# A change to a kernel

A Trainium2 kernel in Tile for eight cores. Each change is traced through the code before it is run; then its result is given, and at the end why.

## The inputs

From the reference program:

~~~python
D_MODEL = 1024
BATCH = 1
SEQ = 512
DEPTH = 2
CHUNK = 64
N_A = DEPTH - DEPTH // 2
N_B = DEPTH // 2
EPS = 1e-6
DN_HEADS = 8
DN_HEAD_DIM = 128
DN_W = DN_HEADS * DN_HEAD_DIM
DN_CONV = 4
SW_Q_HEADS = 16
SW_KV_HEADS = 2
SW_HEAD_DIM = 64
SW_W = SW_Q_HEADS * SW_HEAD_DIM
SW_KV_W = SW_KV_HEADS * SW_HEAD_DIM
WINDOW = 128
WINDOW_CHUNKS = WINDOW // CHUNK
MEM_LEN = 256
MEM_HEADS = 4
MEM_HEAD_DIM = 128
MEM_W = MEM_HEADS * MEM_HEAD_DIM
D_FF = -(-8 * D_MODEL // (3 * 256)) * 256
A_IN = 4 * DN_W + 2 * DN_HEADS + MEM_W
A_OUT = DN_W + MEM_W
B_IN = SW_W + MEM_W
B_OUT = SW_W + MEM_W
kernel_name = 'yoco_gated_deltanet_swa_sink_alibi_memory'
~~~

The reference program's inputs, by name, type and shape, before any split over the cores:

~~~text
x: bfloat16 [1, 512, 1024]
mem: bfloat16 [1, 256, 1024]
a_norm: bfloat16 [1, 1024]
a_w_in: bfloat16 [1, 1024, 4624]
a_conv: bfloat16 [1, 4, 3072]
a_A_log: bfloat16 [1, 8]
a_dt_bias: bfloat16 [1, 8]
a_out_norm: bfloat16 [1, 128]
a_w_out: bfloat16 [1, 1536, 1024]
kv_norm: bfloat16 [1024]
w_kv: bfloat16 [1024, 256]
k_norm: bfloat16 [64]
b_norm: bfloat16 [1, 1024]
b_w_in: bfloat16 [1, 1024, 1536]
b_q_norm: bfloat16 [1, 64]
b_sinks: bfloat16 [1, 16]
b_w_out: bfloat16 [1, 1536, 1024]
mem_norm: bfloat16 [2, 1024]
w_mem_kv: bfloat16 [2, 1024, 1024]
mem_q_norm: bfloat16 [2, 128]
mem_k_norm: bfloat16 [2, 128]
ffn_norm: bfloat16 [2, 1024]
w_gate_up: bfloat16 [2, 1024, 5632]
w_down: bfloat16 [2, 2816, 1024]
~~~

## The kernel

This version passes the check below. Parts that the changes do not touch are left out, as marked.

~~~python
from concourse import mybir
import concourse.bass as bass
AF = mybir.ActivationFunctionType
ALU = mybir.AluOpType
AX = mybir.AxisListType
BF = mybir.dt.bfloat16
HF = mybir.dt.float16
F32 = mybir.dt.float32
I32 = mybir.dt.int32
ENGINES = {mybir.EngineType.Activation, mybir.EngineType.SP, mybir.EngineType.PE, mybir.EngineType.DVE,
           mybir.EngineType.Pool}
GROUPS = [list(range(8))]
EPS = 1e-6
NL = "natural_log_exp_and_others"
ET_SET = "exp_and_others"
CORES = ("core_a", "core_b", "hbm")
KO = (0, 1, 4, 5, 2, 3, 6, 7)
AG2 = "R p f -> S p R f"
AG3 = "R p k f -> S p k R f"
A2A = "R p S f -> S p R f"
def input_shard_spec():
    return {
        "x": (None, CORES, None),
        "w_mem_kv": (None, None, CORES),
        "w_down": (None, CORES, None),
        "a_A_log": (None, CORES),
        "a_dt_bias": (None, CORES),
    }
def kernel(tc, ins, outs):
    nc = tc.nc
    with tc.sbuf_pool(name="sb", bufs=1) as pool, tc.psum_pool(name="pp", bufs=8) as pp:
        with tc.manual_schedule(engines=ENGINES):
            _body(tc, nc, pool, pp, ins, outs[0])
def _body(tc, nc, pool, pp, ins, out):
    V, S, PE, G, SP = nc.vector, nc.scalar, nc.tensor, nc.gpsimd, nc.sync
    count = [0]
    cur_pool = [pool]
    F5 = ("f5", 4)
    G1 = ("g1", 4)
    TAGS = {"hall": 6, "xall": ("hall", 6), "part": ("hall", 6), "rx": ("hall", 6),
            "w4": 4, "wproj": 4, "wgu": 1, "wdn": 1, "wout": 1,
            "xrow": 2, "hT": 3, "BT": 6, "X": 4, "XT": 4, "Y": 4,
            "junk": 2, "hb": 2, "ffna": 3, "ffnt": F5, "ffnu": F5,
            "bqr": F5, "bqln": F5, "kTt": F5, "qTt": F5, "vTt": F5, "zTt": F5, "kln": F5, "kr": F5, "Gm": F5,
            "dg": F5, "mj": 1,
            "lr": 2, "rz": 2, "so": 2, "ge": 1,
            "kraw": G1, "kg": G1, "ksq": G1, "db": G1, "sqk": G1, "W0": G1, "kst": G1, "ETr": G1, "vst": G1, "wn": G1, "un": G1, "R": G1,
            "mqsq": 1, "mqn": 1, "mqT": 1, "mpe": 1, "mpn": 1, "mpT": 1, "mo": 2}
    MAIN = {"hall", "xall", "part", "rx", "w4", "wproj", "wgu", "wdn", "wout", "xrow", "hT", "junk", "hb",
            "mqsq", "mqn", "mqT", "mpe", "mpn", "mpT", "mo", "mqss", "mqln", "mqrs", "mnm", "msm", "mrc", "ss", "ln", "rs"}
    def sb(shape, dt=BF, name=None, main=False):
        count[0] += 1
        kw = {}
        if name in TAGS:
            v = TAGS[name]
            kw = dict(tag=v[0], bufs=v[1]) if isinstance(v, tuple) else dict(tag=name, bufs=v)
        p = pool if main or name in MAIN else cur_pool[0]
        return p.tile(list(shape), dt, name="%s_%d" % (name or "t", count[0]), **kw)
    def mb(shape, dt=BF, name=None):
        return sb(shape, dt, name, main=True)
    class Scope:
        def __init__(self, name):
            self.cm = tc.sbuf_pool(name=name, bufs=1)
            cur_pool[0] = self.cm.__enter__()
        def close(self):
            self.cm.__exit__(None, None, None)
            cur_pool[0] = pool
    def ps(shape, dt=F32):
        return pp.tile(list(shape), dt, name="bank", tag="bank")
    def act(out_, in_, func, **kw):
        return S.activation(out_, in_, func, **kw)
    def exchange(pieces, kind, pattern, between=None):
        with tc.collective(replica_groups=GROUPS, shared_outs=[o for o, _ in pieces], sems=len(pieces)) as cc:
            incs = []
            for sem, (o, i) in zip(cc.sems, pieces):
                if callable(i):
                    i = i()
                incs.append(cc.remote_dma_broadcast_einops(o, i, remote_sem=sem, **{kind: pattern}))
            if between is not None:
                between()
            for sem, inc, (o, _) in zip(cc.sems, incs, pieces):
                cc.wait_inc(sem, inc, acquire=[o])
    def gate(dst, src):
        G.tensor_copy(dst, src)
# ... lines 85 to 87 left out
    S.dma_start(out=x0[64:128, :], in_=xin[:, 512:1024])
    vecA = sb([8, 128], BF, "vecA")
    S.dma_start(out=vecA[:], in_=ins["a_norm"][0].rearrange("(k c) -> k c", c=128))
    S.preload_act_table_set(NL)
    pid_sp = SP.partition_id()
    pid_v = V.partition_id()
    vecs = [sb([40, 128], BF, "vecB"), sb([64, 128], BF, "vecC"), sb([16, 128], BF, "vecD")]
    rows = {}
    r0 = [0, 0, 0]
    def vec(b, key, src, n, eng=SP):
        eng.dma_start(out=vecs[b][r0[b]:r0[b] + n, :], in_=src)
        rows[key] = (b, r0[b])
        r0[b] += n
# ... lines 101 to 104 left out
    SP.dma_start(out=wba[:], in_=win[:, :, 4096:4112])
    wproj = [sb([128, 8, 128], BF, "wproj") for _ in range(4)]
    wk, wq, wv, wz = wproj
    def load_proj(w, j):
        SP.dma_start(out=w[:], in_=win[:, :, bass.ds(pid_sp * 128 + j * 1024, 128)])
    mem = sb([128, 2, 1024], BF, "w4")
    SP.dma_start(out=mem[:], in_=ins["mem"][0].rearrange("(t p) d -> p t d", p=128))
    wmem = sb([128, 2, 8, 128], BF, "w4")
    for i in range(2):
        SP.dma_start(out=wmem[:, i, :, :], in_=ins["w_mem_kv"][i].rearrange("(k p) n -> p k n", p=128))
    for j in range(3):
        vec(0, "conv%d" % j, ins["a_conv"][0][:, bass.ds(pid_sp * 128 + j * 1024, 128)], 4)
    vec(0, "mk", ins["mem_k_norm"][:, :], 2)
    alog = sb([128, 2], BF, "alog")
# ... lines 119 to 125 left out
    V.tensor_tensor(out=xr[:], in0=ii[:], in1=jj[:], op=ALU.bitwise_xor)
# ... lines 127 to 129 left out
    V.tensor_tensor(out=dif[:], in0=ii[:], in1=jj[:], op=ALU.subtract)
# ... lines 131 to 133 left out
    def pool_pow(o, i, e):
        G.tensor_tensor(out=o, in0=i, in1=pows[:, e:e + 1].to_broadcast([128, i.shape[-1]]), op=ALU.pow)
# ... lines 136 to 141 left out
    pairsum = mb([128, 128], F32, "pairsum")
    V.scalar_tensor_tensor(pairsum[:], xrf[:], 64.0, ident32[:], ALU.is_equal, ALU.add)
    epst = mb([128, 1], F32, "epst")
    V.memset(epst[:], EPS)
# ... lines 146 to 150 left out
    G.memset(warmt[:], 0.0)
    def warm(n, cols=512):
        p = ps([128, 512])
        for i in range(n):
            PE.matmul(p[:, 0:cols], lhsT=warmt[:, 0:128], rhs=warmt[:, 0:cols], start=True, stop=True)
    def halves(t):
        return [t[:, 0:256], t[:, 256:512]]
    def row_norm(xs, fill=0):
        ss = sb([128, 2], F32, "ss")
        for a in range(2):
            junk = sb([128, 256], BF, "junk")
            act(junk[:], xs[a], AF.Square, accum_out=ss[:, a:a + 1])
        p = ps([128, 1])
        for a in range(2):
            PE.matmul(p[:], lhsT=pairsum[:], rhs=ss[:, a:a + 1], start=(a == 0), stop=(a == 1))
        if fill:
            warm(fill)
        ln = sb([128, 1], F32, "ln")
        act(ln[:], p[:], AF.Ln, scale=1.0 / 1024.0, bias=epst[:])
        rs = sb([128, 1], F32, "rs")
        act(rs[:], ln[:], AF.Exp, scale=-0.5)
        pts = []
        for a in range(2):
            hb = sb([128, 256], HF, "hb")
            V.tensor_scalar(hb[:], xs[a], rs[:], None, ALU.mult)
            pt = ps([128, 2, 128], HF)
            for j in range(2):
                PE.transpose(pt[:, j, :], hb[:, j * 128:(j + 1) * 128], identh[:])
            pts.append(pt)
        return pts
    def add_halves(o, p, x):
        for a in range(2):
            V.tensor_tensor(out=halves(o)[a], in0=halves(p)[a], in1=halves(x)[a], op=ALU.add)
    def kpos(k):
        return (k % 4) // 2 * 4 + k // 4 * 2 + k % 2
    def gain_out(pts, g):
        h = sb([128, 8, 64], HF, "hT")
        gv = g.rearrange("p (h a b) -> p a b h", h=2, a=2)
        for a in range(2):
            V.tensor_tensor(
                out=h[:, a * 4:(a + 1) * 4, :].rearrange("p (h b) q -> p b h q", h=2),
                in0=pts[a][:].rearrange("p b (h q) -> p b h q", h=2),
                in1=gv[:, a].unsqueeze(3).to_broadcast([128, 2, 2, 64]), op=ALU.mult)
        return h
    def gather(h, between=None):
        a = [sb([128, 4, 512], HF, "hall") for _ in range(2)]
        exchange([(a[n][:].rearrange("p k (r f) -> p k r f", r=8), h[:, n * 4:n * 4 + 4, :]) for n in range(2)],
                 "repeat", AG3, between)
        return lambda k: a[kpos(k) // 4][:, kpos(k) % 4, :]
    ones32 = mb([128, 128], F32, "ones32")
    V.memset(ones32[:], 1.0)
# ... lines 202 to 214 left out
    def level_consts(ls):
        for l in ls:
            ge = sb([128, 128], F32, "ge")
            V.tensor_scalar(ge[:], xm[:], float(2 ** l), None, ALU.is_ge)
            m = mb([128, 128], HF, "lmask")
            V.scalar_tensor_tensor(m[:], xm[:], float(2 ** (l + 1)), ge[:], ALU.is_lt, ALU.mult)
            lmask.append(m)
# ... lines 222 to 228 left out
    def load_cols(b):
        p = ps([128, r0[b]], BF)
        PE.transpose(p[:], vecs[b][0:r0[b], :], identb[0:r0[b], 0:r0[b]])
        vcs[b] = mb([128, r0[b]], F32, "vc")
        V.tensor_copy(vcs[b][:], p[:])
    def col(key, n=1, off=0):
        b, r = rows[key]
        return vcs[b][:, r + off:r + off + n]
    scope = Scope("a")
    load_cols(2)
    dconv = mb([128, 12, 128], BF, "dconv")
    xpads = []
    memT = sb([128, 8, 256], BF, "w4")
    wmg = sb([128, 2, 8, 128], HF, "w4")
    mss = sb([128, 2], F32, "mss")
    mrs = sb([128, 2], F32, "mrs")
# ... lines 245 to 266 left out
        V.tensor_tensor(out=mevb[:], in0=onesb[:].unsqueeze(1).to_broadcast([128, 2, 128]),
                        in1=mev[:].unsqueeze(2).to_broadcast([128, 2, 128]), op=ALU.mult)
# ... lines 269 to 288 left out
    def mem_keys():
        kraw, kg, ksq = pkh
        pks = ps([128, 2, 256])
        for i in range(2):
            PE.matmul(pks[:, i, :], lhsT=ones128[:], rhs=ksq[:, i, :], start=True, stop=False)
            for t in range(2):
                PE.matmul(pks[:, i, t * 128:(t + 1) * 128], lhsT=mevb[:, t, :], rhs=identb[:], start=False, stop=(t == 1))
        kln = sb([128, 2, 256], F32, "kln")
        act(kln[:], pks[:], AF.Ln)
        kr = sb([128, 2, 256], F32, "kr")
        act(kr[:], kln[:], AF.Exp, scale=-0.5)
        kr_.append(kr)
    def mem_keys2():
        kraw, kg, ksq = pkh
        pv = ps([128, 2, 2, 128], HF)
        for i in range(2):
            for t in range(2):
                PE.transpose(pv[:, i, t, :], kraw[:, i, t * 128:(t + 1) * 128], identh[:])
        for i in range(2):
            act(kg[:, i, :], kraw[:, i, :], AF.Copy, scale=col("mk", 1, i))
        G.tensor_tensor(out=kvsel[:, 0, :, :], in0=kg[:], in1=kr_[0][:], op=ALU.mult)
        return pv
    def mem_values(pv):
        for t in range(2):
            act(kvsel[:, 1, :, t * 128:(t + 1) * 128], pv[:, :, t, :], AF.Copy, scale=mrs[:, t:t + 1])
    def mem_send():
        kvmine = sb([128, 2, 256], HF, "kvmine")
        V.tensor_copy(kvmine[:].unsqueeze(1), kvsel[:, bass.ds(pid_v // 4, 1), :, :])
        exchange([(mkv[:].rearrange("p r i c -> p r (i c)"), kvmine[:].rearrange("p i c -> p (i c)"))], "repeat", AG2,
                 lambda: load_rest(kvmine[0:1, 0, 0:1]))
    pkh, kr_ = [], []
    hall = gather(h0, during_gather)
# ... lines 321 to 339 left out
    for e in range(2):
        SP.dma_start(out=sinkb[e * 64:(e + 1) * 64, :], in_=ins["b_sinks"][:, e * 8:(e + 1) * 8].to_broadcast([64, 8]))
    def load_ffn(i, after=None):
        w = sb([128, 2, 8, 352], BF, "wgu")
        if after is not None:
            gate(w[0:1, 0, 0, 0:1], after)
        src = ins["w_gate_up"][i].rearrange("(k p) n -> p k n", p=128)
        for g in range(2):
            SP.dma_start(out=w[:, g, :, :], in_=src[:, :, bass.ds(pid_sp * 352 + g * 2816, 352)])
        d = sb([128, 3, 1024], BF, "wdn")
        if after is None:
            load_down(i, d)
        return w, d
    def load_down(i, d):
        SP.dma_start(out=d[:, 0:2, :], in_=ins["w_down"][i][0:256, :].rearrange("(k p) n -> p k n", p=128))
        SP.dma_start(out=d[0:96, 2, :], in_=ins["w_down"][i][256:352, :])
    wout, ffnw, wqb = [], [], []
    wkv = mb([128, 8, 256], BF, "wkv")
    winb = ins["b_w_in"][0].rearrange("(k p) n -> p k n", p=128)
    def load_rest(after):
        w = sb([128, 12, 1024], BF, "wout")
        wout.append(w)
        gate(w[0:1, 8, 0:1], after)
        src = ins["a_w_out"][0].rearrange("(k p) n -> p k n", p=128)
        for a in (2, 0, 1):
            SP.dma_start(out=w[:, a * 4:(a + 1) * 4, :], in_=src[:, a * 4:(a + 1) * 4, :])
        ffnw.append(load_ffn(0))
        SP.dma_start(out=wkv[:], in_=ins["w_kv"][:, :].rearrange("(k p) n -> p k n", p=128))
    mkv = mb([128, 8, 2, 256], HF, "mkv")
    def bc4(t):
        return t.unsqueeze(2).to_broadcast([128, 4, 128])
    def c4(t):
        return t.rearrange("p (c i) -> p c i", c=4)
    def rep4(t):
        return t.unsqueeze(1).to_broadcast([128, 4, 128])
    def project(w, p=None, part=(0, 8)):
        p = ps([128, 512]) if p is None else p
        for n in range(*part):
            k = KO[n]
            PE.matmul(p[:], lhsT=w[:, k, :], rhs=hall(k), start=(n == 0), stop=(n == 7))
        return p
    def silu_tanh(p, name):
        t = sb([128, 512], F32, name + "t")
        act(t[:], p[:], AF.Tanh, scale=0.5)
        return t
    def silu2(p, name, t=None):
        t = silu_tanh(p, name) if t is None else t
        o = sb([128, 512], HF, name)
        V.scalar_tensor_tensor(o[:], t[:], 1.0, p[:], ALU.add, ALU.mult)
        return o
    def conv(j, xp, pc=None, taps=(0, 4)):
        pc = ps([128, 512]) if pc is None else pc
        for tap in range(*taps):
            PE.matmul(pc[:], lhsT=dconv[:, j * 4 + tap, :], rhs=xp[:, tap:tap + 512], start=(tap == 0), stop=(tap == 3))
        return pc
    pba = ps([128, 4, 16])
    for t in range(4):
        for k in range(8):
            PE.matmul(pba[:, t, :], lhsT=hall(k)[:, t * 128:(t + 1) * 128], rhs=wba[:, k, :],
                      start=(k == 0), stop=(k == 7))
    ta = sb([128, 4, 1], F32, "ta")
    V.tensor_scalar(ta[:], pba[:, :, bass.ds(pid_v + 8, 1)], alog[:, 1:2], None, ALU.add)
    az = sb([128, 4], F32, "az")
    V.scalar_tensor_tensor(az[:], ta[:, :, 0], -1.0, ta[:, :, 0], ALU.mult, ALU.max)
    tb = sb([128, 4, 1], F32, "tb")
    V.tensor_copy(tb[:], pba[:, :, bass.ds(pid_v, 1)])
    expa = sb([128, 1], F32, "expa")
    act(expa[:], alog[:, 0:1], AF.Exp)
# ... lines 408 to 416 left out
    gr = sb([128, 4], F32, "gr")
    V.scalar_tensor_tensor(gr[:], ta[:, :, 0], 0.0, la[:], ALU.max, ALU.add)
    V.tensor_scalar(gr[:], gr[:], expa[:], -1.0, ALU.mult, ALU.mult)
    V.tensor_scalar(eb[:], eb[:], 1.0, None, ALU.add)
    beta = sb([128, 4], F32, "beta")
    V.reciprocal(beta[:], eb[:])
# ... lines 423 to 428 left out
    V.tensor_tensor(out=dg[:], in0=rep4(ident32[:]), in1=bc4(gc[:]), op=ALU.mult)
# ... lines 430 to 434 left out
    V.tensor_tensor(out=db[:], in0=rep4(identh[:]), in1=bc4(beta[:]), op=ALU.mult)
# ... lines 436 to 445 left out
    def hs(h):
        return slice(h * 256, h * 256 + 256)
    def cs(h):
        return slice(2 * h, 2 * h + 2)
    for h in range(2):
        for tap in range(4):
# ... lines 452 to 454 left out
    for h in range(2):
        kTt = sb([128, 256], F32, "kTt")
        act(kTt[:], pcks[h][:], AF.Tanh, scale=0.5)
        V.scalar_tensor_tensor(kT[:, hs(h)], kTt[:], 1.0, pcks[h][:], ALU.add, ALU.mult)
        V.tensor_tensor(out=sqk[:, hs(h)], in0=kT[:, hs(h)], in1=kT[:, hs(h)], op=ALU.mult)
    for h in range(2):
        Gm = sb([128, 2, 128], F32, "Gm")
        V.tensor_tensor(out=Gm[:], in0=pG[:, cs(h), :], in1=negm[:].unsqueeze(1).to_broadcast([128, 2, 128]), op=ALU.add)
        for c in range(2):
            act(ETs[h][:, c, :], Gm[:, c, :], AF.Exp, bias=ngc[:, 2 * h + c:2 * h + c + 1])
# ... lines 465 to 468 left out
    for h in range(2):
        for c in (2 * h, 2 * h + 1):
            PE.matmul(pss[:, c:c + 1], lhsT=sqk[:, c * 128:(c + 1) * 128], rhs=onesb[:, 0:1], start=True, stop=True)
            PE.matmul(pKK[:, c, :], lhsT=kT[:, c * 128:(c + 1) * 128], rhs=kT[:, c * 128:(c + 1) * 128],
                      start=True, stop=True)
    S.copy(xpads[1][:, 3:515], ppq[:])
    pv_ = mem_keys2()
    ssk = sb([128, 4], F32, "ssk")
    V.tensor_scalar(ssk[:], pss[:], 4.0 * EPS, None, ALU.add)
    rinv = sb([128, 4], F32, "rinv")
    V.reciprocal(rinv[:], ssk[:])
    W0 = sb([128, 4, 128], HF, "W0")
    MT = sb([128, 4, 128], HF, "MT")
    def level_mask(l, eng, parts=1):
        b = sb([128, 4, 128], HF, "BT")
        n = 4 // parts
        for a in range(parts):
            eng.tensor_tensor(out=b[:, a * n:(a + 1) * n, :], in0=MT[:, a * n:(a + 1) * n, :],
                              in1=lmask[l][:].unsqueeze(1).to_broadcast([128, n, 128]), op=ALU.mult)
        return b
    B0 = sb([128, 4, 128], HF, "BT")
    B1 = sb([128, 4, 128], HF, "BT")
    XT0 = []
    for h in range(2):
        for c in (2 * h, 2 * h + 1):
            V.scalar_tensor_tensor(W0[:, c, :], pB[:, c, :], rinv[:, c:c + 1], ETs[h][:, c - 2 * h, :], ALU.mult, ALU.mult)
        V.tensor_tensor(out=MT[:, cs(h), :], in0=pKK[:, cs(h), :], in1=W0[:, cs(h), :], op=ALU.mult)
        V.tensor_tensor(out=B0[:, cs(h), :], in0=MT[:, cs(h), :],
                        in1=lmask[0][:].unsqueeze(1).to_broadcast([128, 2, 128]), op=ALU.mult)
        XT = sb([128, 2, 128], HF, "XT")
        V.tensor_tensor(out=XT[:], in0=identh[:].unsqueeze(1).to_broadcast([128, 2, 128]), in1=B0[:, cs(h), :],
                        op=ALU.subtract)
        XT0.append(XT)
    V.tensor_tensor(out=B1[:], in0=MT[:], in1=rep4(lmask[1][:]), op=ALU.mult)
    ppv = project(wv)
    pcq = conv(0, xpads[1])
    S.copy(xpads[2][:, 3:515], ppv[:])
    expG = sb([128, 4, 128], F32, "expG")
    act(expG[:], pG[:], AF.Exp)
    mem_values(pv_)
    qt_ = silu_tanh(pcq, "qT")
    def mem_attention(i, h, result):
# ... lines 511 to 523 left out
        if i:
            act(ln[:], ss[:], AF.Ln, scale=1.0 / 128.0, bias=epst[:])
            act(rs[:], ln[:], AF.Exp, scale=-0.5)
        else:
            V.tensor_scalar(ln[:], ss[:], 1.0 / 128.0, EPS, ALU.mult, ALU.add)
            pool_pow(rs[:], ln[:], 0)
        yield
        qn = sb([128, 2, 128], F32, "mqn")
        V.tensor_tensor(out=qn[:], in0=pq[:].rearrange("p (a d) -> p a d", a=2),
                        in1=rs[:].unsqueeze(2).to_broadcast([128, 2, 128]), op=ALU.mult)
        yield
        pt = ps([128, 2, 128])
        for a in range(2):
            PE.transpose(pt[:, a, :], qn[:, a, :], ident32[:])
        yield
        qt = sb([128, 2, 128], HF, "mqT")
        V.tensor_scalar(qt[:], pt[:], col("mq", 1, i), 128.0 ** -0.5, ALU.mult, ALU.mult)
        yield
        psc = ps([128, 2, 256])
# ... lines 543 to 546 left out
        yield
        nm = sb([128, 2], F32, "mnm")
        V.tensor_reduce(out=nm[:], in_=psc[:], axis=AX.X, op=ALU.max, negate=True)
        yield
        pe = sb([128, 2, 256], HF, "mpe")
        sm = sb([128, 2], F32, "msm")
        for a in range(2):
            act(pe[:, a, :], psc[:, a, :], AF.Exp, bias=nm[:, a:a + 1], accum_out=sm[:, a:a + 1])
            yield
        rc = sb([128, 2], F32, "mrc")
        V.reciprocal(rc[:], sm[:])
        pn = sb([128, 2, 256], HF, "mpn")
        for a in range(2):
            V.tensor_scalar(pn[:, a, :], pe[:, a, :], rc[:, a:a + 1], None, ALU.mult)
        yield
        ptp = ps([128, 2, 2, 128], HF)
        for a in range(2):
            for t in range(2):
                PE.transpose(ptp[:, a, t, :], pn[:, a, t * 128:(t + 1) * 128], identh[:])
        yield
        pT = sb([128, 2, 2, 128], HF, "mpT")
        V.tensor_copy(pT[:], ptp[:])
        yield
        po = ps([128, 4, 64])
        for hd in range(4):
            f, a = hd // 2, hd % 2
            for t in range(2):
                PE.matmul(po[:, hd, :], lhsT=mkv[:, 4 + hd, i, t * 128:(t + 1) * 128],
                          rhs=pT[:, a, t, f * 64:(f + 1) * 64], start=(t == 0), stop=(t == 1))
        yield
        mo = sb([128, 4, 64], HF, "mo")
        S.copy(mo[:], po[:])
        result.append(mo)
        yield
    og = sb([128, 512], HF, "og")
    AT = sb([128, 4, 128], HF, "AT")
    ETr = sb([128, 4, 128], HF, "ETr")
    qd = sb([128, 4, 128], HF, "qd")
    sqq = sb([128, 512], BF, "sqq")
    kd = sb([128, 4, 128], HF, "kd")
    kb = sb([128, 4, 128], HF, "kb")
    vb = sb([128, 4, 128], HF, "vb")
    kst = sb([128, 4, 128], HF, "kst")
# ... lines 590 to 595 left out
    ppz = ps([128, 512])
    def pool_scale(o, i, sc, c0, n):
        G.tensor_tensor(out=o[:, c0:c0 + n, :], in0=i[:, c0:c0 + n, :],
                        in1=sc[:, c0:c0 + n].unsqueeze(2).to_broadcast([128, n, 128]), op=ALU.mult)
    def extras():
        qT = sb([128, 512], HF, "qT")
        for h in range(2):
            V.scalar_tensor_tensor(qT[:, hs(h)], qt_[:, hs(h)], 1.0, pcq[:, hs(h)], ALU.add, ALU.mult)
        pcv = ps([128, 512])
        conv(2, xpads[2], pcv, (0, 2))
# ... lines 606 to 615 left out
        vT = sb([128, 512], HF, "vT")
        V.scalar_tensor_tensor(vT[:, hs(0)], vt[:, hs(0)], 1.0, pcv[:, hs(0)], ALU.add, ALU.mult)
        yield
        S.copy(kst[:], ptk[:])
        V.scalar_tensor_tensor(vT[:, hs(1)], vt[:, hs(1)], 1.0, pcv[:, hs(1)], ALU.add, ALU.mult)
        pool_pow(nrm[:], ssk[:], 1)
        yield
# ... lines 623 to 625 left out
        yield
        S.copy(vst[:], ptv[:])
        project(wz, ppz, (0, 3))
        yield
# ... lines 630 to 645 left out
        zT = sb([128, 512], HF, "zT")
        V.scalar_tensor_tensor(zT[:, hs(0)], zt[:, hs(0)], 1.0, ppz[:, hs(0)], ALU.add, ALU.mult)
        for h in range(2):
            G.tensor_tensor(out=rE[:, cs(h)], in0=rinv[:, cs(h)], in1=ETs[h][:, :, 127], op=ALU.mult)
        pool_scale(kd, kst, rE, 0, 3)
        yield
        V.scalar_tensor_tensor(zT[:, hs(1)], zt[:, hs(1)], 1.0, ppz[:, hs(1)], ALU.add, ALU.mult)
        G.tensor_tensor(out=qd[:, 1:4, :], in0=c4(qT[:])[:, 1:4, :], in1=expG[:, 1:4, :], op=ALU.mult)
        yield
# ... lines 655 to 659 left out
        V.tensor_scalar(zs[:], zT[:], col("on"), 0.5, ALU.mult, ALU.mult)
        yield
    def delta():
        cur = []
        for h in range(2):
# ... lines 665 to 667 left out
            X = sb([128, 2, 128], HF, "X")
            if h:
                V.tensor_copy(X[:], pX[:])
            else:
                S.copy(X[:], pX[:])
            cur.append((X, XT0[h]))
        mem_send()
# ... lines 675 to 678 left out
        for l in range(1, 7):
# ... lines 680 to 685 left out
            for h in range(2):
                Y = sb([128, 2, 128], HF, "Y")
# ... lines 688 to 691 left out
            if l < 6:
                for h in range(2):
# ... lines 694 to 697 left out
                    pXs.append(p)
            else:
                warm(1)
            yield
            nxt = []
            if l < 6:
# ... lines 704 to 706 left out
                for h in range(2):
                    nx = sb([128, 2, 128], HF, "X")
                    S.copy(nx[:], pXs[h][:])
                    nxt.append(nx)
            p = ps([128, 4, 128])
# ... lines 712 to 717 left out
            for h in range(2):
                nxt_ = sb([128, 2, 128], HF, "XT")
                V.tensor_copy(nxt_[:], p[:, cs(h), :])
                xts.append(nxt_)
            nxt = list(zip(nxt or [None, None], xts))
            yield
            cur = nxt
        TT = [cur[c // 2][1][:, c % 2, :] for c in range(4)]
        warm(1)
        pw, pu = ps([128, 4, 128]), ps([128, 4, 128])
        for c in range(4):
# ... lines 729 to 731 left out
        un = sb([128, 4, 128], HF, "un")
        S.copy(un[:], pu[:])
        wn = sb([128, 4, 128], HF, "wn")
        V.tensor_copy(wn[:, 1:4, :], pw[:, 1:4, :])
        warm(1)
        yield
        pQ, pR = ps([128, 2, 128]), ps([128, 4, 128])
# ... lines 739 to 744 left out
        st = [None] + [sb([128, 128], HF, "st%d" % c) for c in range(1, 4)]
        S.copy(st[1][:], pSs[0][:])
        Qs = []
        for c in (1, 2):
            Q = sb([128, 128], HF, "Q%d" % c)
            V.scalar_tensor_tensor(Q[:], identh[:], expG[:, c, 127:128], pQ[:, c - 1, :], ALU.mult, ALU.add)
            Qs.append(Q)
        PE.matmul(pR[:, 1:4, :], lhsT=identh[:], rhs=qd[:, 1:4, :], start=True, stop=False)
        for c in range(1, 4):
            PE.matmul(pR[:, c, :], lhsT=wn[:, c, :], rhs=AT[:, c, :], start=False, stop=(c == 3))
        R = sb([128, 4, 128], HF, "R")
        S.copy(R[:, 1:4, :], pR[:, 1:4, :])
        PE.matmul(pOs[0][:, 0, :], lhsT=un[:, 0, :], rhs=AT[:, 0, :], start=True, stop=True)
        PE.matmul(pOs[0][:, 1, :], lhsT=un[:, 1, :], rhs=AT[:, 1, :], start=True, stop=False)
# ... lines 759 to 763 left out
        def square(h):
            so = sb([128, 256], BF, "so")
            act(so[:], pOs[h][:], AF.Square)
            oz = sb([128, 256], F32, "rz")
            V.tensor_tensor(out=oz[:], in0=pOs[h][:].rearrange("p c i -> p (c i)"), in1=zs[:, hs(h)], op=ALU.mult)
            sos.append(so)
            ozs.append(oz)
# ... lines 771 to 791 left out
    def out_part(i, p, src, ks, first, last):
        for n, k in enumerate(ks):
            for f in range(2):
                PE.matmul(p[f * 64:(f + 1) * 64, :], lhsT=src(k), rhs=wout[i][:, k, f * 512:(f + 1) * 512],
                          start=(first and n == 0), stop=(last and n == len(ks) - 1))
    mo = []
    def mem_out():
        po0s.append(ps([128, 512]))
        out_part(0, po0s[0], lambda k: mo[0][:, k - 8, :], range(8, 12), True, False)
        warm(4)
    ex, ms = extras(), mem_attention(0, h0, mo)
    for n, _ in enumerate(delta()):
# ... lines 804 to 806 left out
    for _ in ms:
        pass
    oall = mb([128, 8, 64], HF, "oall")
    exchange([(oall[:], og[:].rearrange("p (s f) -> p s f", s=8))], "rearrange", A2A, mem_out)
    scope.close()
    scope = Scope("b")
    def ffn(i, hall, xs, outs_, spread=None):
        wgu, wdn = ffnw[i]
        a = []
        for m in range(3):
            n = 128 if m < 2 else 96
            pg_, pu_ = ps([128, 512]), ps([128, 512])
            for kk in (KO[:4], KO[4:]):
                for g, p in ((0, pg_), (1, pu_)):
                    for k in kk:
                        PE.matmul(p[0:n, :], lhsT=wgu[:, g, k, m * 128:m * 128 + n], rhs=hall(k),
                                  start=(k == KO[0]), stop=(k == KO[7]))
            t = sb([128, 512], F32, "ffnt")
            act(t[0:n, :], pg_[0:n, :], AF.Tanh, scale=0.5)
            u = sb([128, 512], F32, "ffnu")
            V.scalar_tensor_tensor(u[0:n, :], t[0:n, :], 1.0, pg_[0:n, :], ALU.add, ALU.mult)
            av = sb([128, 512], HF, "ffna")
            V.scalar_tensor_tensor(av[0:n, :], u[0:n, :], 0.5, pu_[0:n, :], ALU.mult, ALU.mult)
            a.append(av)
        S.preload_act_table_set(NL)
        def down(j):
            def emit():
                part = sb([128, 8, 256], HF, "part")
                for s2 in range(4):
                    p = ps([128, 2, 256])
                    for s in range(2):
                        for m in range(3):
                            n = 128 if m < 2 else 96
                            for f in range(2):
                                c0 = f * 512 + j * 256
                                tok = (s2 * 2 + s) * 64
                                PE.matmul(p[f * 64:(f + 1) * 64, s, :], lhsT=a[m][0:n, tok:tok + 64],
                                          rhs=wdn[0:n, m, c0:c0 + 256], start=(m == 0), stop=(m == 2))
                    if s2 % 2:
                        S.copy(part[:, s2 * 2:s2 * 2 + 2, :], p[:])
                    else:
                        V.tensor_copy(part[:, s2 * 2:s2 * 2 + 2, :], p[:])
                return part[:]
            return emit
        rx = [sb([128, 8, 256], HF, "rx") for _ in range(2)]
        def finish(j):
            p = ps([128, 256])
            for r in range(8):
                PE.matmul(p[:], lhsT=identh[:], rhs=rx[j][:, r, :], start=(r == 0), stop=(r == 7))
            V.tensor_tensor(out=outs_[j], in0=p[:], in1=xs[:, j * 256:(j + 1) * 256], op=ALU.add)
        n = 2 if spread is None else 4
        with tc.collective(replica_groups=GROUPS, shared_outs=[t[:] for t in rx + (spread or [])], sems=n) as cc:
            incs = [cc.remote_dma_broadcast_einops(rx[j][:], down(j)(), remote_sem=cc.sems[j], rearrange=A2A)
                    for j in range(2)]
            warm(2)
            for j in range(2):
                cc.wait_inc(cc.sems[j], incs[j], acquire=[rx[j][:]])
                finish(j)
                if spread is None:
                    warm(3)
                else:
                    incs.append(cc.remote_dma_broadcast_einops(spread[j][:], outs_[j], remote_sem=cc.sems[2 + j], repeat=AG2))
            for j in range(2, n):
                cc.wait_inc(cc.sems[j], incs[j], acquire=[spread[j - 2][:]])
        return rx
    po0 = po0s[0]
    out_part(0, po0, lambda k: oall[:, k, :], range(8), False, True)
    x1 = sb([128, 512], F32, "xrow")
    add_halves(x1, po0, x0)
    h1 = gain_out(row_norm(halves(x1), 3), col("ffn_norm0", 8))
    S.preload_act_table_set(ET_SET)
    hall1 = gather(h1, lambda: warm(9))
    gate(wmq[1][0:1, 0, 0:1], hall1(7)[0:1, 0:1])
    for a in range(4):
        w = sb([128, 2, 1024], BF, "w4")
        if a == 0:
            gate(w[0:1, 0, 0:1], hall1(7)[0:1, 0:1])
        SP.dma_start(out=w[:], in_=winb[:, a * 2:a * 2 + 2, 0:1024])
        wqb.append(w)
    SP.dma_start(out=wmq[1][:], in_=winb[:, :, 1024:1536])
    alib = sb([128, 8, 128], F32, "alib")
    di = sb([128, 128], I32, "di")
    G.iota(di[:], pattern=[[-1, 128]], base=64, channel_multiplier=1)
    df = sb([128, 128], F32, "df")
    V.tensor_copy(df[:], di[:])
    V.tensor_scalar(df[64:128, :], df[64:128, :], -64.0, None, ALU.add)
    V.scalar_tensor_tensor(df[:], df[:], -1.0, df[:], ALU.mult, ALU.min)
    for t in range(8):
        V.tensor_scalar(alib[0:64, t, :], df[0:64, :], 2.0 ** (-(t + 1) / 2.0), None, ALU.mult)
        V.tensor_scalar(alib[64:128, t, :], df[64:128, :], 2.0 ** (-(t + 9) / 2.0), None, ALU.mult)
    val = sb([128, 8], F32, "val")
    G.memset(val[:], 0.0)
    G.memset(val[:, 0:1], -1e30)
    vcol = sb([128, 1], F32, "vcol")
    V.tensor_copy(vcol[:], val[:, bass.ds(pid_v, 1)])
    V.tensor_scalar(alib[:, :, 0:64], alib[:, :, 0:64], vcol[:], None, ALU.add)
    scs = [sb([128, 2, 129], F32, "sc%d" % g) for g in range(4)]
    for g in range(4):
        V.tensor_copy(scs[g][:, :, 128:129], sinkb[:, g % 2 * 4 + g // 2:g % 2 * 4 + g // 2 + 3:2].unsqueeze(2))
    kvall = sb([128, 9, 256], HF, "kvall")
    G.memset(kvall[:, 0, :], 0.0)
    kng = sb([128, 1], F32, "kng")
    V.tensor_scalar(kng[:], col("kn"), col("bq"), 64.0 ** -0.5, ALU.mult, ALU.mult)
    x2 = sb([128, 512], F32, "xrow")
    rx = ffn(0, hall1, x1, halves(x2))
    ffnw.append(load_ffn(1, after=rx[1][0:1, 0, 0:1]))
    pt2 = row_norm(halves(x2), 3)
    hk = gain_out(pt2, col("kv_norm", 8))
    hb_ = gain_out(pt2, col("b_norm", 8))
    mo2 = []
    ma = mem_attention(1, hb_, mo2)
    def mem_steps(n):
        for _ in range(n):
            next(ma, None)
    def load_out1():
        w1 = sb([128, 12, 1024], BF, "wout")
        wout.append(w1)
        gate(w1[0:1, 0, 0:1], kvm[0:1, 0:1])
        SP.dma_start(out=w1[:, 8:12, :], in_=ins["b_w_out"][0][1024:1536, :].rearrange("(k p) n -> p k n", p=128))
        for e in range(2):
            SP.dma_start(out=w1[e * 64:(e + 1) * 64, 0:8, :],
                         in_=ins["b_w_out"][0][e * 512:(e + 1) * 512, :].rearrange("(t d) n -> d t n", d=64))
        load_down(1, ffnw[1][1])
    pkT = ps([128, 2, 64])
    for k in range(8):
        PE.matmul(pkT[:, 0, :], lhsT=wkv[:, k, 0:128], rhs=hk[:, kpos(k), :], start=(k == 0), stop=(k == 7))
    for k in range(8):
# ... lines 934 to 938 left out
    pvv = ps([128, 128])
    for k in range(8):
        for f in range(2):
            PE.matmul(pvv[f * 64:(f + 1) * 64, :], lhsT=hk[:, kpos(k), :], rhs=wkv[:, k, 128:256], start=(k == 0), stop=(k == 7))
    mem_steps(4)
    pks_ = ps([128, 128])
    PE.matmul(pks_[:], lhsT=blk64s[:], rhs=ksq_[:], start=True, stop=True)
    kvm = sb([128, 256], HF, "kvm")
    kln_ = sb([128, 128], F32, "knln")
    act(kln_[:], pks_[:], AF.Ln, bias=epst[:])
    act(kln_[:], kln_[:], AF.Exp, scale=-0.5)
    V.tensor_copy(kvm[:, 128:256], pvv[:])
    V.scalar_tensor_tensor(kvm[:, 0:128], pkT[:].rearrange("p a q -> p (a q)"), kng[:], kln_[:], ALU.mult, ALU.mult)
    kcat = sb([128, 2, 128], HF, "kcat")
    vcat = sb([128, 128], HF, "vcat")
    exchange([(kvall[:, 1:9, :], kvm[:])], "repeat", AG2, load_out1)
    mem_steps(2)
    V.tensor_copy(kcat[:, :, 64:128], kvm[:, 0:128].rearrange("p (a q) -> p a q", a=2))
    V.tensor_copy(vcat[64:128, :], kvm[64:128, 128:256])
    pq = ps([128, 512])
    for k in range(8):
        if k == 3:
            mem_steps(2)
        if k == 6:
            mem_steps(1)
        for f in range(2):
            PE.matmul(pq[f * 64:(f + 1) * 64, :], lhsT=hb_[:, kpos(k), :],
                      rhs=wqb[k // 2][:, k % 2, f * 512:(f + 1) * 512], start=(k == 0), stop=(k == 7))
    mem_steps(2)
    warm(3)
    qraw, qTs, sqs = [], [], []
    ss8 = sb([128, 8], F32, "ss8")
    for a in range(2):
        q = sb([128, 256], HF, "qraw%d" % a)
        if a:
            V.tensor_copy(q[:], pq[:, 256:512])
        else:
            S.copy(q[:], pq[:, 0:256])
        qraw.append(q)
    for a in range(2):
        sq = sb([128, 4, 64], F32, "qsq%d" % a)
        act(sq[:], pq[:, a * 256:(a + 1) * 256].rearrange("p (t d) -> p t d", t=4), AF.Square)
        sqs.append(sq)
    for a in range(2):
        pt = ps([128, 2, 128], HF)
        for u in range(2):
            PE.transpose(pt[:, u, :], qraw[a][:, u * 128:(u + 1) * 128], identh[:])
        t = sb([128, 2, 128], HF, "bqT%d" % a)
        if a:
            S.copy(t[:], pt[:])
        else:
            V.tensor_copy(t[:], pt[:])
        qTs.append(t)
    for a in range(2):
        V.tensor_reduce(out=ss8[:, a * 4:(a + 1) * 4], in_=sqs[a][:], axis=AX.X, op=ALU.add)
    act(ss8[:], ss8[:], AF.Ln, scale=1.0 / 64.0, bias=epst[:])
    rs8 = sb([128, 8], F32, "rs8")
    act(rs8[:], ss8[:], AF.Exp, scale=-0.5)
    V.tensor_copy(kcat[:, :, 0:64].unsqueeze(1),
                  kvall[:, bass.ds(pid_v, 1), 0:128].rearrange("p r (a q) -> p r a q", a=2))
    V.tensor_copy(vcat[0:64, :].unsqueeze(1), kvall[0:64, bass.ds(pid_v, 1), 128:256])
    warm(3)
    pas = []
    for a in range(2):
        p = ps([128, 4, 128])
        for i in range(4):
            for e in range(2):
                PE.matmul(p[e * 64:(e + 1) * 64, i, :],
                          lhsT=qTs[i // 2][a * 64:(a + 1) * 64, i % 2, e * 64:(e + 1) * 64],
                          rhs=kcat[a * 64:(a + 1) * 64, int(e != a), :], start=True, stop=True)
        pas.append(p)
    warm(4)
    prs_, dens, prns = [], [], []
    pos = [ps([128, 4, 64]) for _ in range(2)]
    def normalise(g, eng):
        rd = sb([128, 2], F32, "rd%d" % g)
        V.reciprocal(rd[:], dens[g][:])
        prn = sb([128, 2, 128], HF, "probn%d" % g)
        for i in range(2):
            V.tensor_scalar(prn[:, i, :], prs_[g][:, i, 0:128], rd[:, i:i + 1], None, ALU.mult)
        ppt = ps([128, 2, 128], HF)
        for i in range(2):
            PE.transpose(ppt[:, i, :], prn[:, i, :], identh[:])
        pT = sb([128, 2, 128], HF, "pTb%d" % g)
        if eng is S:
            S.copy(pT[:], ppt[:])
        else:
            V.tensor_copy(pT[:], ppt[:])
        return pT
    def values(g, pT):
        i0 = g % 2 * 2
        for e in range(2):
            PE.matmul(pos[g // 2][e * 64:(e + 1) * 64, i0:i0 + 2, :], lhsT=vcat[:, e * 64:(e + 1) * 64],
                      rhs=pT[:, :, e * 64:(e + 1) * 64], start=True, stop=True)
    pTs = []
    for g in range(4):
        a, i0 = g // 2, g % 2 * 2
        nm = sb([128, 2], F32, "nmx%d" % g)
        for i in range(2):
            t = 2 * (i0 + i) + a
            V.scalar_tensor_tensor(scs[g][:, i, 0:128], pas[a][:, i0 + i, :], rs8[:, t:t + 1], alib[:, t, :],
                                   ALU.mult, ALU.add)
        V.tensor_reduce(out=nm[:], in_=scs[g][:], axis=AX.X, op=ALU.max, negate=True)
        pr_ = sb([128, 2, 129], HF, "prob%d" % g)
        den = sb([128, 2], F32, "den%d" % g)
        if g == 0:
            mem_steps(1)
        for i in range(2):
            act(pr_[:, i, :], scs[g][:, i, :], AF.Exp, bias=nm[:, i:i + 1], accum_out=den[:, i:i + 1])
        prs_.append(pr_)
        dens.append(den)
        mem_steps(2)
        if g >= 2:
            pTs.append(normalise(g - 2, V))
        warm(3 if g < 3 else 1)
    mem_steps(20)
    po1 = ps([128, 512])
    out_part(1, po1, lambda k: mo2[0][:, k - 8, :], range(8, 12), True, False)
    pTs.append(normalise(2, V))
    for g in range(2):
        values(g, pTs[g])
    pTs.append(normalise(3, S))
    obs = [sb([128, 4, 64], HF, "ob%d" % a) for a in range(2)]
    V.tensor_copy(obs[0][:], pos[0][:])
    for g in range(2, 4):
        values(g, pTs[g])
    S.copy(obs[1][:], pos[1][:])
    out_part(1, po1, lambda k: obs[k % 2][:, k // 2, :], (0, 2, 4, 6, 1, 3, 5, 7), False, True)
    warm(2)
    x3 = sb([128, 512], F32, "xrow")
    add_halves(x3, po1, x2)
    h3 = gain_out(row_norm(halves(x3), 3), col("ffn_norm1", 8))
    S.preload_act_table_set(ET_SET)
    hall3 = gather(h3, lambda: warm(9))
    xo = [sb([128, 256], BF, "xo%d" % j) for j in range(2)]
    xall = [sb([128, 8, 256], BF, "xall") for _ in range(2)]
    ffn(1, hall3, x3, [t[:] for t in xo], xall)
    ov = out[0].rearrange("(r q) (h j c) -> j h q r c", r=8, h=2, j=2)
    for j in range(2):
        SP.dma_start(out=ov[j][0], in_=xall[j][0:64, :, :])
        S.dma_start(out=ov[j][1], in_=xall[j][64:128, :, :])
    scope.close()
~~~

## The check

Each version is built for the chip and then run in the instruction-level simulator with its race detector on. The run must end, and the outputs must be finite and agree with the reference within bounds. A version can fail by a data race, a semaphore race, a deadlock, NaN or inf, wrong values, a read of memory that it has not written, or a refusal by the build. The simulator fills memory that was never written with NaN and refuses most reads of bytes that still belong to an earlier tile. Tile gives a tile its slot at its first write; tiles of one tag take their slots in the order in which the code first writes them, while other ready work may be reordered; a deadlock over slots is found when the kernel is built.

## Change 1, to the kernel above

~~~diff
--- before.py
+++ after.py
@@ -37,7 +37,7 @@
     cur_pool = [pool]
     F5 = ("f5", 4)
     G1 = ("g1", 4)
-    TAGS = {"hall": 6, "xall": ("hall", 6), "part": ("hall", 6), "rx": ("hall", 6),
+    TAGS = {"hall": 2, "xall": 2, "part": 2, "rx": 4,
             "w4": 4, "wproj": 4, "wgu": 1, "wdn": 1, "wout": 1,
             "xrow": 2, "hT": 3, "BT": 6, "X": 4, "XT": 4, "Y": 4,
             "junk": 2, "hb": 2, "ffna": 3, "ffnt": F5, "ffnu": F5,
@@ -46,7 +46,7 @@
             "lr": 2, "rz": 2, "so": 2, "ge": 1,
             "kraw": G1, "kg": G1, "ksq": G1, "db": G1, "sqk": G1, "W0": G1, "kst": G1, "ETr": G1, "vst": G1, "wn": G1, "un": G1, "R": G1,
             "mqsq": 1, "mqn": 1, "mqT": 1, "mpe": 1, "mpn": 1, "mpT": 1, "mo": 2}
-    MAIN = {"hall", "xall", "part", "rx", "w4", "wproj", "wgu", "wdn", "wout", "xrow", "hT", "junk", "hb",
+    MAIN = {"hall", "w4", "wproj", "wgu", "wdn", "wout", "xrow", "hT", "junk", "hb",
             "mqsq", "mqn", "mqT", "mpe", "mpn", "mpT", "mo", "mqss", "mqln", "mqrs", "mnm", "msm", "mrc", "ss", "ln", "rs"}
     def sb(shape, dt=BF, name=None, main=False):
         count[0] += 1
@@ -565,7 +565,10 @@
                 PE.transpose(ptp[:, a, t, :], pn[:, a, t * 128:(t + 1) * 128], identh[:])
         yield
         pT = sb([128, 2, 2, 128], HF, "mpT")
-        V.tensor_copy(pT[:], ptp[:])
+        if i:
+            S.copy(pT[:], ptp[:])
+        else:
+            V.tensor_copy(pT[:], ptp[:])
         yield
         po = ps([128, 4, 64])
         for hd in range(4):
@@ -830,44 +833,46 @@
             a.append(av)
         S.preload_act_table_set(NL)
         def down(j):
-            def emit():
-                part = sb([128, 8, 256], HF, "part")
-                for s2 in range(4):
-                    p = ps([128, 2, 256])
-                    for s in range(2):
-                        for m in range(3):
-                            n = 128 if m < 2 else 96
-                            for f in range(2):
-                                c0 = f * 512 + j * 256
-                                tok = (s2 * 2 + s) * 64
-                                PE.matmul(p[f * 64:(f + 1) * 64, s, :], lhsT=a[m][0:n, tok:tok + 64],
-                                          rhs=wdn[0:n, m, c0:c0 + 256], start=(m == 0), stop=(m == 2))
-                    if s2 % 2:
-                        S.copy(part[:, s2 * 2:s2 * 2 + 2, :], p[:])
-                    else:
-                        V.tensor_copy(part[:, s2 * 2:s2 * 2 + 2, :], p[:])
-                return part[:]
-            return emit
-        rx = [sb([128, 8, 256], HF, "rx") for _ in range(2)]
+            part = sb([128, 8, 128], HF, "part")
+            for s4 in range(2):
+                p = ps([128, 4, 128])
+                for s in range(4):
+                    for m in range(3):
+                        n = 128 if m < 2 else 96
+                        for f in range(2):
+                            c0 = f * 512 + j * 128
+                            tok = (s4 * 4 + s) * 64
+                            PE.matmul(p[f * 64:(f + 1) * 64, s, :], lhsT=a[m][0:n, tok:tok + 64],
+                                      rhs=wdn[0:n, m, c0:c0 + 128], start=(m == 0), stop=(m == 2))
+                if s4:
+                    S.copy(part[:, 4:8, :], p[:])
+                else:
+                    V.tensor_copy(part[:, 0:4, :], p[:])
+            return part[:]
+        rx = [sb([128, 8, 128], HF, "rx") for _ in range(4)]
         def finish(j):
-            p = ps([128, 256])
+            p = ps([128, 128])
             for r in range(8):
                 PE.matmul(p[:], lhsT=identh[:], rhs=rx[j][:, r, :], start=(r == 0), stop=(r == 7))
-            V.tensor_tensor(out=outs_[j], in0=p[:], in1=xs[:, j * 256:(j + 1) * 256], op=ALU.add)
-        n = 2 if spread is None else 4
-        with tc.collective(replica_groups=GROUPS, shared_outs=[t[:] for t in rx + (spread or [])], sems=n) as cc:
-            incs = [cc.remote_dma_broadcast_einops(rx[j][:], down(j)(), remote_sem=cc.sems[j], rearrange=A2A)
-                    for j in range(2)]
-            warm(2)
-            for j in range(2):
+            V.tensor_tensor(out=outs_[j // 2][:, j % 2 * 128:j % 2 * 128 + 128], in0=p[:],
+                            in1=xs[:, j * 128:(j + 1) * 128], op=ALU.add)
+        with tc.collective(replica_groups=GROUPS, shared_outs=[t[:] for t in rx] + (spread or []),
+                           sems=4 if spread is None else 8) as cc:
+            incs = [cc.remote_dma_broadcast_einops(rx[j][:], down(j), remote_sem=cc.sems[j], rearrange=A2A)
+                    for j in range(4)]
+            for j in range(4):
                 cc.wait_inc(cc.sems[j], incs[j], acquire=[rx[j][:]])
                 finish(j)
                 if spread is None:
-                    warm(3)
+                    warm(1)
                 else:
-                    incs.append(cc.remote_dma_broadcast_einops(spread[j][:], outs_[j], remote_sem=cc.sems[2 + j], repeat=AG2))
-            for j in range(2, n):
-                cc.wait_inc(cc.sems[j], incs[j], acquire=[spread[j - 2][:]])
+                    incs.append(cc.remote_dma_broadcast_einops(
+                        spread[j], outs_[j // 2][:, j % 2 * 128:j % 2 * 128 + 128],
+                        remote_sem=cc.sems[4 + j], repeat=AG2))
+            if spread is None:
+                warm(2)
+            for j in range(4, len(incs)):
+                cc.wait_inc(cc.sems[j], incs[j], acquire=[spread[j - 4]])
         return rx
     po0 = po0s[0]
     out_part(0, po0, lambda k: oall[:, k, :], range(8), False, True)
@@ -909,7 +914,7 @@
     V.tensor_scalar(kng[:], col("kn"), col("bq"), 64.0 ** -0.5, ALU.mult, ALU.mult)
     x2 = sb([128, 512], F32, "xrow")
     rx = ffn(0, hall1, x1, halves(x2))
-    ffnw.append(load_ffn(1, after=rx[1][0:1, 0, 0:1]))
+    ffnw.append(load_ffn(1, after=rx[3][0:1, 0, 0:1]))
     pt2 = row_norm(halves(x2), 3)
     hk = gain_out(pt2, col("kv_norm", 8))
     hb_ = gain_out(pt2, col("b_norm", 8))
@@ -957,15 +962,13 @@
     V.tensor_copy(vcat[64:128, :], kvm[64:128, 128:256])
     pq = ps([128, 512])
     for k in range(8):
-        if k == 3:
+        if k == 6:
             mem_steps(2)
-        if k == 6:
-            mem_steps(1)
         for f in range(2):
             PE.matmul(pq[f * 64:(f + 1) * 64, :], lhsT=hb_[:, kpos(k), :],
                       rhs=wqb[k // 2][:, k % 2, f * 512:(f + 1) * 512], start=(k == 0), stop=(k == 7))
-    mem_steps(2)
-    warm(3)
+    mem_steps(1)
+    warm(2)
     qraw, qTs, sqs = [], [], []
     ss8 = sb([128, 8], F32, "ss8")
     for a in range(2):
@@ -984,19 +987,16 @@
         for u in range(2):
             PE.transpose(pt[:, u, :], qraw[a][:, u * 128:(u + 1) * 128], identh[:])
         t = sb([128, 2, 128], HF, "bqT%d" % a)
-        if a:
-            S.copy(t[:], pt[:])
-        else:
-            V.tensor_copy(t[:], pt[:])
+        V.tensor_copy(t[:], pt[:])
         qTs.append(t)
+    V.tensor_copy(kcat[:, :, 0:64].unsqueeze(1),
+                  kvall[:, bass.ds(pid_v, 1), 0:128].rearrange("p r (a q) -> p r a q", a=2))
+    V.tensor_copy(vcat[0:64, :].unsqueeze(1), kvall[0:64, bass.ds(pid_v, 1), 128:256])
     for a in range(2):
         V.tensor_reduce(out=ss8[:, a * 4:(a + 1) * 4], in_=sqs[a][:], axis=AX.X, op=ALU.add)
     act(ss8[:], ss8[:], AF.Ln, scale=1.0 / 64.0, bias=epst[:])
     rs8 = sb([128, 8], F32, "rs8")
     act(rs8[:], ss8[:], AF.Exp, scale=-0.5)
-    V.tensor_copy(kcat[:, :, 0:64].unsqueeze(1),
-                  kvall[:, bass.ds(pid_v, 1), 0:128].rearrange("p r (a q) -> p r a q", a=2))
-    V.tensor_copy(vcat[0:64, :].unsqueeze(1), kvall[0:64, bass.ds(pid_v, 1), 128:256])
     warm(3)
     pas = []
     for a in range(2):
@@ -1041,20 +1041,17 @@
         V.tensor_reduce(out=nm[:], in_=scs[g][:], axis=AX.X, op=ALU.max, negate=True)
         pr_ = sb([128, 2, 129], HF, "prob%d" % g)
         den = sb([128, 2], F32, "den%d" % g)
-        if g == 0:
-            mem_steps(1)
         for i in range(2):
             act(pr_[:, i, :], scs[g][:, i, :], AF.Exp, bias=nm[:, i:i + 1], accum_out=den[:, i:i + 1])
         prs_.append(pr_)
         dens.append(den)
-        mem_steps(2)
-        if g >= 2:
-            pTs.append(normalise(g - 2, V))
+        mem_steps((3, 3, 2, 0)[g])
+        if g:
+            pTs.append(normalise(g - 1, V))
         warm(3 if g < 3 else 1)
     mem_steps(20)
     po1 = ps([128, 512])
     out_part(1, po1, lambda k: mo2[0][:, k - 8, :], range(8, 12), True, False)
-    pTs.append(normalise(2, V))
     for g in range(2):
         values(g, pTs[g])
     pTs.append(normalise(3, S))
@@ -1072,7 +1069,7 @@
     hall3 = gather(h3, lambda: warm(9))
     xo = [sb([128, 256], BF, "xo%d" % j) for j in range(2)]
     xall = [sb([128, 8, 256], BF, "xall") for _ in range(2)]
-    ffn(1, hall3, x3, [t[:] for t in xo], xall)
+    ffn(1, hall3, x3, [t[:] for t in xo], [t[:, :, c:c + 128] for t in xall for c in (0, 128)])
     ov = out[0].rearrange("(r q) (h j c) -> j h q r c", r=8, h=2, j=2)
     for j in range(2):
         SP.dma_start(out=ov[j][0], in_=xall[j][0:64, :, :])
~~~

### Trace

1. The hunks in order.
   - TAGS: `hall` goes from 6 shared slots to 2. `xall` 2, `part` 2 and `rx` 4 become tags of their own.
   - MAIN: `xall`, `part` and `rx` leave it, so they come from the current scope's pool.
   - `mem_attention`: for i=1 the `mpT` copy moves to ScalarE.
   - `ffn`: four 128-column sends replace two of 256; 4 or 8 semaphores; `warm` counts change; `spread` becomes a list of APs.
   - `load_ffn(1, after=rx[3]...)` replaces `rx[1]`.
   - Query loop: the `mem_steps` counts change, and `warm(3)` becomes `warm(2)`.
   - Both `bqT` copies go to V; the `kcat`/`vcat` copies from `kvall` move earlier.
   - Softmax loop: `normalise(g - 1, V)` for g=1..3, with new step counts. `normalise(2, V)` after the loop goes.
   - The last call passes four slices of `xall`.

2. Slots of `hall`. Three gathers write two tiles each, [128,4,512] HF, 4096 B per partition. Does hall1 land on bytes still being read? It reuses both slots of `hall`. The printed readers of `hall` are `project`, `pba` and earlier work, all before `scope.close()` of scope a, and `og` and `oall` depend on that work. `hall3` follows `ffn(0, hall1, ...)` and the two gates on `hall1(7)`. Each gather is a collective naming its tiles in `shared_outs`, and Tile holds a slot until all accessors of the earlier tile are done. Peers need this core's ready signal before they write. The producers of h1 and h3 come after those readers, so no cycle forms.

3. Scope memory. `ffn` runs only after `scope = Scope("b")`, so `rx`, `part` and `xall` live in b, over bytes that scope a may have used. Remote writes into b already occur: `kvall = sb(...)` is there and rows 1:9 arrive by exchange. The release of a's tiles precedes the collective's readiness for `rx`, because `rx` is listed in `shared_outs`.
   Space: the old group was 6 × 4096 = 24576 B in main. Now main holds 8192 B, and b holds 2×4096 + 2×2048 + 4×2048 = 20480 B. Main plus a shrinks by 16384 B; main plus b grows by 4096 B. The total cannot be formed because allocations are left out.

4. `down(j)`. `p = ps([128, 4, 128])` is 512 fp32, exactly one 2 KiB bank. For s4=0, s=0: m=0,1,2, each with f=0 then f=1. First trip: tok=0, c0=j*128 and 512+j*128. Middle: s4=1, s=0 gives tok=256. Last: s4=1, s=3 gives tok=448; at j=3, f=1, c0=896, ending at 1024, inside `wdn`.
   Does a `start` erase an open group? f=0 writes quadrants 0–1, f=1 writes 2–3, so the two open groups are in different quadrants. The next s starts only after m=2 of the previous one. By the Trainium skill's PSUM page a start clears bits and not data, so finished columns survive. The copies fill `part[:, 0:4]` and `part[:, 4:8]`, all 8 destinations.

5. Two `part` slots for four sends. Trips: j=0 slot 0, j=1 slot 1, j=2 slot 0, j=3 slot 1. Can j=2's `V.tensor_copy` overwrite a source still being sent? The send takes `part[:]` as its operand and is an accessor; the slot passes on only after its accessors complete. Could that wait be circular? Send 0 needs the peers' readiness, which each gives on entering the collective once its `rx` (and `xall`) slots are free, before any receive wait. No peer needs send 2 to let send 0 finish. All four sends precede the first `wait_inc`. The chain ends.

6. Receive side. `A2A` maps [p, S, f] to [p, R, f]; `part` and `rx[j]` are both [128,8,128] HF. `cc.wait_inc(cc.sems[j], incs[j], acquire=[rx[j][:]])` precedes `finish(j)`. Each semaphore carries one piece, so no two streams share a count: sems 0–3 receive, 4–7 spread. `finish` sums eight identity matmuls into [128,128] and adds `xs[:, j*128:...]`. Outputs: j=0 → `outs_[0][:,0:128]`, 1 → `[0][:,128:256]`, 2 → `[1][:,0:128]`, 3 → `[1][:,128:256]`; column numbers agree with c0.

7. Spread. The list is xall[0] cols 0, 128, then xall[1] cols 0, 128, the same order as j. Each destination is [128,8,128] with row step 256, the source [128,128] BF. `sems=8` covers index 4+3=7. `incs` has 4+4 entries, and the last loop acquires `spread[0..3]`. Both halves of each `xall` are acquired before the output DMAs. `finish(1)` writes the other half of `xo[0]` while send 4 reads the first half: disjoint columns. Rows of 256 B are below the DMA page's line-rate size, a speed matter; `oall` sends smaller rows.

8. Reuse of `rx` in ffn(1): slots 0–3 again. The last readers are `finish` in ffn(0) and, for rx[3], the gate into `wgu`. That gate waits for ffn(0)'s reads of the single `wgu` slot, already ahead of the collective. ffn(1) needs the new `wgu`, so the gate runs first. Closed.

9. `S.copy(pT[:], ptp[:])`: ScalarE may read fp16 PSUM and write SBUF; shapes are equal. Only its engine changes.

10. `mem_steps`. Before the softmax loop the old count is 4+2+2+1+2=11, the new 4+2+2+1=9; then 3, 3, 2, 0. Lines at the start of `mem_attention` are left out, so exact phases are not known, but `mem_steps(20)` finishes it: 13 printed yields from `rs` onward. `mo2[0]` exists before `out_part`. Each segment keeps its own internal order.
   Banks in the softmax loop: at most 2 `pas`, one `mem_attention` bank or two at a hand-over, one `ppt` and one `warm`. `pos` gets slots only at `values`. That stays under eight.

11. `normalise`: at g=1 it reads `dens[0]`, `prs_[0]`; at g=3, `dens[2]`. Then `values(0)`, `values(1)` use pTs[0], pTs[1]; `normalise(3, S)` is appended fourth, before `values(3)`. All indices exist when read.

12. Moved `kcat` copies. They read `kvall` row `pid_v`; rows 1:9 were acquired in the exchange and row 0 was memset. `kcat[:, :, 0:64]` and `vcat[0:64]` are written before the `pas` and `values` matmuls. V stalling there holds up no peer, because `kvm` was written and sent earlier.

13. Weighing: no definite fault is found. The riskiest new access is the write of `part` for j=2 over j=0's send source, closed by slot release after `remote_dma_broadcast_einops(rx[j][:], down(j), ...)`. Lesser risks are the unsummed 4 KiB in scope b and eight semaphores in one collective. The forecast is a pass.

Verdict before the run: it passes the check (chance of passing: 83 in 100).

### Result

The version passed the check.

## Why change 1 passed

A near version deadlocked:

~~~text
concourse.bass_interp.DeadlockException: Deadlock detected!
Tile part_348_1998 (needed by I-2024, InstTensorCopy from kernel.py::850) is waiting for a slot of tag 'hall' of pool 'sb' (bufs=6); all of that tag's slots are held by rx_344_1992, rx_345_1993, rx_346_1994, rx_347_1995, xall_333_1917, xall_334_1918.
If the tiles on a line above must be live at the same time, raise bufs= for their tag or give some of them another tag.
Core 0, ins I-2051, InstRemoteDMABroadcastHostgenTriggerAnt from kernel.py::861 deadlocked waiting for instruction I-2024, InstTensorCopy from kernel.py::850 to complete in instruction I-2051
[cut]
~~~

From that version to this one:

~~~diff
--- before.py
+++ after.py
@@ -38,5 +38,5 @@
     F5 = ("f5", 4)
     G1 = ("g1", 4)
-    TAGS = {"hall": 6, "xall": ("hall", 6), "part": ("hall", 6), "rx": ("hall", 6),
+    TAGS = {"hall": 2, "xall": 2, "part": 2, "rx": 4,
             "w4": 4, "wproj": 4, "wgu": 1, "wdn": 1, "wout": 1,
             "xrow": 2, "hT": 3, "BT": 6, "X": 4, "XT": 4, "Y": 4,
@@ -47,5 +47,5 @@
             "kraw": G1, "kg": G1, "ksq": G1, "db": G1, "sqk": G1, "W0": G1, "kst": G1, "ETr": G1, "vst": G1, "wn": G1, "un": G1, "R": G1,
             "mqsq": 1, "mqn": 1, "mqT": 1, "mpe": 1, "mpn": 1, "mpT": 1, "mo": 2}
-    MAIN = {"hall", "xall", "part", "rx", "w4", "wproj", "wgu", "wdn", "wout", "xrow", "hT", "junk", "hb",
+    MAIN = {"hall", "w4", "wproj", "wgu", "wdn", "wout", "xrow", "hT", "junk", "hb",
             "mqsq", "mqn", "mqT", "mpe", "mpn", "mpT", "mo", "mqss", "mqln", "mqrs", "mnm", "msm", "mrc", "ss", "ln", "rs"}
     def sb(shape, dt=BF, name=None, main=False):
~~~

Four `rx` tiles, two `xall` tiles and at least one `part` tile must be live together in `ffn(1, ...)`. `shared_outs=[t[:] for t in rx] + (spread or [])` claims all of `rx` and `xall` for the collective, while `down(j)` must still fill `part` before the first send.

The line that keeps this right is `"hall": 2, "xall": 2, "part": 2, "rx": 4`. Each name has its own slots, so `part` never competes with the receive buffers. The four `part` tiles take two slots in turn. The third waits for the first send, which needs nothing from the third.

The near version keeps one tag `hall` with 6 slots. Its message lists all six as held by `rx_344_1992` to `rx_347_1995` and the two `xall` tiles, so `part_348_1998` gets none. I-2024, the copy into it, cannot run, and the send I-2051 waits for I-2024. The `rx` tiles are freed only after `finish(j)` has read them, and the code puts `finish(j)` behind the sends, so the wait is a cycle.

The kernel before the change survives with the shared tag because 2 `rx` + 2 `xall` + 2 `part` is exactly 6. The rule comes from the message and the language's slot tags: tiles live at the same time need that many slots of their tag.

On a chip. No chip run of this version is shown, and a pass in the simulator leaves that open.

The trace in hindsight. Step 5 decided it: two `part` slots for four sends, and a wait that ends because the first send needs nothing from the third. Its remark that all sends precede the first `wait_inc` is true but is not what ends the wait: `wait_inc` only declares a count and holds no engine. The trace came close to the cause but did not count live tiles: 4 `rx` + 2 `xall` + 2 `part` make 8, against 6 slots under the old shared tag. Step 1 only records the separate tags, and step 3 counts their bytes. The ready signals in steps 2 and 5 were assumed, not printed. Step 10 rested partly on left-out lines of `mem_attention`, and step 3 left the space total open. The pass settles for this check that the space fits, that eight semaphores in one collective are accepted and that the new `mem_steps` counts do not deadlock.

To carry over. When a collective's receive buffers are split into more tiles, count the receive, spread and send tiles that must be live together against the slots of each tag they share.
